# A change to a kernel

A Trainium2 kernel in raw Bass. Each change is traced through the code before it is run; then its result is given, and at the end why.

## The inputs

From the reference program:

~~~python
D_MODEL = 2048
BATCH = 1
SEQ = 256
DEPTH = 1
NSA_HEADS = 16
NSA_GROUPS = 4
NSA_HEADS_PER_GROUP = NSA_HEADS // NSA_GROUPS
NSA_HEAD_DIM = 64
NSA_ROPE_DIM = NSA_HEAD_DIM // 4
CMP_BLOCK = 32
CMP_STRIDE = 16
CMP_HIDDEN = 256
SEL_BLOCK = 64
SEL_TOPK = 16
WINDOW = 512
N_NSA_BRANCHES = 3
MLA_HEADS = 16
MLA_Q_RANK = 512
MLA_KV_RANK = 256
MLA_NOPE_DIM = 64
MLA_ROPE_DIM = 32
MLA_V_DIM = 64
PEER_HEADS = 8
PEER_N_KEYS = 128
PEER_N_EXPERTS = PEER_N_KEYS * PEER_N_KEYS
PEER_QUERY_DIM = 256
PEER_TOPK = 16
PEER_TOKEN_BLOCK = 128
N_BRANCHES = 2
ROPE_THETA = 500000.0
NORM_EPS = 1e-6
Q_BLOCK = 128
SEL_Q_BLOCK = 32
NEG_INF = -1e30
FORCE_BONUS = 1e4
IN_SIZES = (NSA_HEADS * NSA_HEAD_DIM,
            N_NSA_BRANCHES * 2 * NSA_GROUPS * NSA_HEAD_DIM,
            N_NSA_BRANCHES * NSA_HEADS,
            MLA_Q_RANK,
            MLA_KV_RANK,
            MLA_ROPE_DIM,
            N_BRANCHES * D_MODEL)
IN_COLS = sum(IN_SIZES)
~~~

The reference program's inputs, by name, type and shape:

~~~text
x: float32 [1, 256, 2048]
c: float32 [1, 2048]
positions: int32 [1, 256]
ada_w: float32 [1, 2048, 12288]
ada_b: float32 [1, 12288]
attn_pre_g: float32 [1, 2048]
attn_post_g: float32 [1, 2048]
w_in: float32 [1, 2048, 7504]
cmp_pe: float32 [1, 2, 32, 64]
cmp_w1: float32 [1, 2, 2048, 256]
cmp_b1: float32 [1, 2, 256]
cmp_w2: float32 [1, 2, 256, 64]
mla_q_norm_g: float32 [1, 512]
mla_w_q_up: float32 [1, 512, 1536]
mla_kv_norm_g: float32 [1, 256]
mla_w_kv_up: float32 [1, 256, 2048]
w_branch_nsa: float32 [1, 1024, 2048]
w_branch_mla: float32 [1, 1024, 2048]
w_out: float32 [1, 2048, 2048]
ffn_pre_g: float32 [1, 2048]
ffn_post_g: float32 [1, 2048]
peer_w_q: float32 [1, 2048, 2048]
peer_sub_keys: float32 [1, 8, 2, 128, 128]
peer_u: float32 [1, 16384, 2048]
peer_v: float32 [1, 16384, 2048]
~~~

## The kernel

This version passes the check below. Parts that the changes do not touch are left out, as marked.

~~~python
from contextlib import ExitStack
import numpy as np
import concourse.bass as bass
from concourse import mybir
ALU = mybir.AluOpType
ACT = mybir.ActivationFunctionType
AX_X = mybir.AxisListType.X
F32 = mybir.dt.float32
F32R = mybir.dt.float32r
I32 = mybir.dt.int32
U32 = mybir.dt.uint32
P = 128
D = 2048
SEQ = 256
NT = SEQ // P
KD = D // P
NC = 512
HEADS, GROUPS, HD = 16, 4, 64
# ... lines 19 to 22 left out
NCMP = (SEQ - CB) // CS + 1
# ... lines 24 to 34 left out
NSA_SCALE = HD ** -0.5
MLA_SCALE = MD ** -0.5
PH, NK, TOPK = 8, 128, 16
RING = 8
RING0 = 5
BATCH = 4
# ... lines 41 to 48 left out
class Chain:
    def __init__(self, eng, sem):
        self.eng, self.sem, self.n, self.i, self.step = eng, sem, 0, None, 0
    def did(self, ins):
        ins.then_inc(self.sem, 1)
        self.n += 1
        return ins
    def wait(self):
        self.eng.wait_ge(self.sem, self.n if self.i is None else self.i * self.step + self.n)
    def link(self, ins):
        self.did(ins)
        self.wait()
# ... lines 61 to 65 left out
def build(nc, x, c, positions, ada_w, ada_b, attn_pre_g, attn_post_g, w_in, cmp_pe, cmp_w1, cmp_b1, cmp_w2,
          mla_q_norm_g, mla_w_q_up, mla_kv_norm_g, mla_w_kv_up, w_branch_nsa, w_branch_mla, w_out,
          ffn_pre_g, ffn_post_g, peer_w_q, peer_sub_keys, peer_u, peer_v, out):
    mod_dram = nc.dram_tensor("mod_rows", [4, D], F32).ap()
# ... lines 70 to 79 left out
    with ExitStack() as ctx:
# ... lines 81 to 110 left out
        gates = at(o_g, NT, 2, D)
        x_tok = at(o_g, NT, D)
        X0 = at(o_g + 16 * KW, NT, D)
        ada_ring = at(o_e, ADA_SLOTS, D)
        mod_const = at(o_f, 3, KD)
        mod_cols = at(o_f + KW, 2, KD)
        acc = at(o_c, D)
# ... lines 118 to 155 left out
        merged = [at(o_a, D), at(o_e + 24 * KW, D)]
        mergedT = [at(o_a + 8 * KW, KD, P), at(o_f + 16 * KW, KD, P)]
        y, h2T = merged, mergedT
        X = [at(o_g, D), at(o_g + 16 * KW, D)]
        h2 = [at(o_g + 8 * KW, D), at(o_g + 24 * KW, D)]
        gate_a_row = [at(o_c, D), at(o_f + 24 * KW, D)]
        scale_f_row, shift_f_row = at(o_e, D), at(o_e + 8 * KW, D)
        ys = at(o_f + 8 * KW, D)
# ... lines 164 to 168 left out
        sk_raw = at(o_i, 2 * PH, P)
        skT = at(o_p + 19 * KW, 2 * PH, NK)
        ada_late = at(o_p + 19 * KW, D)
        scores = [at(o_i, PH, 2 * NK), at(o_e + 24 * KW, PH, 2 * NK)]
        gate_f_row = at(o_f + 8 * KW, D)
# ... lines 174 to 178 left out
        sq_junk = at(o_s, NC)
        early_u = [o_f, o_c, o_e, o_e + 8 * KW, o_a]
        early_v = [o_w + 8 * KW, o_w + 16 * KW, o_w + 24 * KW, o_w, o_a + 8 * KW]
        Urow0 = [at(o, D) for o in early_u]
        Vrow0 = [at(o, D) for o in early_v]
        first_free = (PH * TOPK) % RING0
        slots_u = [o_p, o_p + 8 * KW, o_p + 16 * KW] + early_u[first_free:] + early_u[:first_free]
        slots_v = [o_f + 16 * KW, o_f + 24 * KW, o_i] + early_v[first_free:] + early_v[:first_free]
        Urow = [at(o, D) for o in slots_u]
        slot_sem = [5, 6, 7] + [(first_free + i) % RING0 for i in range(RING0)]
        sem_base = [16 * len(range(i, PH * TOPK, RING0)) if i < RING0 else 0 for i in slot_sem]
        Vrow = [at(o, D) for o in slots_v]
# ... lines 191 to 216 left out
        ysq = sb("ysq", [P, NT, D // NC])
# ... lines 218 to 237 left out
        coef = sb("coef", [P, TOPK])
        PS = ctx.enter_context(nc.psum_tensor("PS", [P, 8, 512], F32))
        dve_done, pool_done = sem("dve_done"), sem("pool_done")
# ... lines 241 to 256 left out
        rope_ready, q_roped, kdup_ready, y_sum = sem("rope_ready"), sem("q_roped"), sem("kdup_ready"), sem("y_sum")
# ... lines 258 to 287 left out
        u_in = [sem(f"u_in{i}") for i in range(RING)]
        v_in = [sem(f"v_in{i}") for i in range(RING)]
        u0_free, v0_free = sem("u0_free"), sem("v0_free")
        u_free, v_free = sem("u_free"), sem("v_free")
        gelu_ready, coef_ready, diag_ready, y_ready = sem("gelu_ready"), sem("coef_ready"), sem("diag_ready"), sem("y_ready")
        y_scaled, sq_done = sem("y_scaled"), sem("sq_done")
        out_ready, out_stored = sem("out_ready"), sem("out_stored")
        MAIN = (2, 3, 4, 0, 1, 5)
        QTRS = D // NC
        STEPS = tuple((k, 2) for k in range(0, KD, 2))
# ... lines 298 to 301 left out
        for q, (k0, s) in enumerate(STEPS):
            early = s if q == len(STEPS) - 1 else s // 2
            FIRST += [(q, WIDE45, k0 + k) for k in range(s)] + [(q, WIDE23, k0 + k) for k in range(early)]
            FIRST += [(q, TAILS, k0 + k) for k in range(0, s, 2)] + [(q, WIDE23, k0 + k) for k in range(early, s)]
        FIRST_TILES = len(FIRST)
        def first_done(q, kind):
            return max(m + 1 for m, f in enumerate(FIRST) if f[0] == q and f[1] == kind)
        CH_QUP, CH_KVUP, CH_GATE = HEADS * MD // NC, HEADS * 2 * MN // NC, 8
        TAIL0 = len(MAIN) * NC
        TAIL = GM0 - TAIL0
        W_C3, W_C4, W_CMP, W_G0 = 40, 48, 56, 64
        W_QUP = W_G0 + 6 * 8
        W_KVUP = W_QUP + CH_QUP * 2
        W_G5 = W_KVUP + CH_KVUP
        W_BR = W_G5 + 2 * 8
        GATES = (0, 6, 1, 2, 3, 4, 5, 7)
        MIX = 3 * 4 * 8
        def w2_landed(i):
            return 16 * (len(range(i % W2SLOTS, W_BR + MIX, WSLOTS)) + i // W2SLOTS + 1)
        def gate_tile(c_):
            return W_G0 + 8 * c_ if c_ < 6 else W_G5 + 8 * (c_ - 6)
        TB_H = 8
        TURN_AT = (20, 22, 36, 38)
        Q_AT = ((73, 82, MIX, MIX + 2), (82, 88, MIX, MIX + 2))
        SC_AT = ((74, 85, MIX + 1, MIX + 3), (85, 91, MIX + 1, MIX + 3))
# ... lines 327 to 334 stand in the diff
        LAG = 4
        SLOTS = PH * TOPK + LAG
        FIRST1 = 5
        MIX1 = FIRST1 + 2 * UNITS + 8
        def unit_slot(n):
            return FIRST1 + (2 * n if n <= NSA_UNITS else 2 * n + 4)
        def head_slot(p, hh):
            return unit_slot(NSA_UNITS + p) - 2 + hh if p else FIRST1 + hh
        NORM = MIX1 + 63 // 2
        H2_SLOT = NORM + 7
        def mix_slot(i):
            if i < 64:
                return MIX1 + i // 2
            return H2_SLOT + 1 + (i - 64) // 2 if i < MIX else H2_SLOT + 17 + i - MIX
        TOPK_AT, GEXP_AT = (1, 4, 7, 10), 8
        V_BEFORE = {10: 0, 11: 0, 12: 0, 13: 1, 14: 2, 15: 2, 16: 2}
        DOTS_AT = {6: (6, 7, 8, 9), 7: (), 8: (10,), 9: (11,), 10: (12,), 11: (), 12: (13,), 13: ()}
        EARLY_V = (MIX, MIX + 1, MIX + 2)
        ROW0 = 2 * KD
        RMS_X, RMS_LAT, RMS_Y, RMS_X1, RMS_F = 0, 2, 6, 8, 10
        def first_acc(q):
            c0, n = q % 2 * 2 * NC, STEPS[q][1] * P
            return acc[:, c0:c0 + 2 * n]
        ADA_FIRST = [(q, j, 4 * 2 // s) for q, (k0, s) in enumerate(STEPS) for j in range(0, KD, 4 * 2 // s)]
# ... lines 359 to 370 left out
        def _(sp):
            for t in range(NT):
                sp.dma_start(X0[:, t, :], x_v[:, t, :]).then_inc(x_in, 16)
            def load(m, src, cols=NC):
                if m >= WSLOTS:
                    sp.wait_ge(w_used, m - WSLOTS + 1)
                sp.dma_start(wring[:, m % WSLOTS, :, 0:cols], src).then_inc(w_landed[m % WSLOTS], 16)
# ... lines 378 to 380 left out
            for m, (q, kind, k) in enumerate(FIRST):
                sp.wait_ge(ada_used, 1 + m * 4 // 5)
                if kind == TAILS:
                    load(m, win_v[:, k:k + 2, TAIL0:GM0], TAIL)
                else:
                    if m >= WSLOTS:
                        sp.wait_ge(w_used, m - WSLOTS + 1)
                    c0 = (MAIN[0] if kind == WIDE23 else MAIN[2]) * NC
                    sp.dma_start(wide[:, m % WSLOTS, :], win_v[:, k, c0:c0 + 2 * NC]).then_inc(w_landed[m % WSLOTS], 16)
            load_chunk(W_C3, MAIN[3] * NC)
            load_chunk(W_C4, MAIN[4] * NC)
            for k in range(8):
                m = W_CMP + k
                sp.wait_ge(w_used, m - WSLOTS + 1)
                sp.dma_start(w1ring[:, m % WSLOTS, :, :],
# ... lines 396 to 405 left out
            def mix_src(i):
                stage, half, k = i // 32, i // 16 % 2, i % 16
                cols = slice(half * 2 * NC, (half + 1) * 2 * NC)
# ... lines 409 to 411 left out
            def mod_row(dst, k, landed):
                sp.dma_start(dst, mod_dram[k, :].partition_broadcast(P)).then_inc(landed, 16)
            for i in range(MIX):
                m = W_BR + i
                sp.wait_ge(w_used, m - WSLOTS + 1)
                if QUERIES <= i < QUERIES + NARROW:
                    n, k = (i - QUERIES) // 8, 2 * ((i - QUERIES) % 8)
                    sp.dma_start(wring[:, m % WSLOTS, :, :], wpq_v[:, k:k + 2, n * NC:(n + 1) * NC]).then_inc(
                        w_landed[m % WSLOTS], 16)
                else:
                    sp.dma_start(wide[:, m % WSLOTS, :], mix_src(i)).then_inc(w_landed[m % WSLOTS], 16)
                if i == 7:
                    sp.wait_ge(ada_cols, len(STEPS) + 4)
                    sp.wait_ge(mod_stored, 16)
                    mod_row(gate_a_row[0], 0, row_in[0])
                if i == 15:
                    sp.wait_ge(mod_stored, 16 * 4)
                    sp.dma_start(sk_raw, peer_sub_keys.rearrange("l h s n d -> n (l h s) d")).then_inc(sk_in, 16)
                    mod_row(scale_f_row, 2, scale_in)
                if i == 23:
                    mod_row(shift_f_row, 1, shift_in)
                    sp.wait_ge(weighed, UNITS)
                    sp.dma_start(shift_k[0:4, :, :], mod_dram[1, :].rearrange("(a b d) -> b a d", a=4, b=4)).then_inc(shift_in, 16)
                if i == 39:
                    sp.wait_ge(merged_ready, 4)
                    sp.dma_start(X[0], x_v[:, 0, :]).then_inc(x2_in[0], 16)
            sp.wait_ge(weighed, 2 * UNITS)
            sp.dma_start(mod_rows[0:16, :], mod_dram[0:4, :].rearrange("k (n c) -> (k n) c", n=4)).then_inc(row_in[1], 16)
            for i in range(MIX):
                if i >= W2SLOTS:
                    sp.wait_ge(w2_used, i - W2SLOTS + 1)
                sp.dma_start(wide2[:, i % W2SLOTS, :], mix_src(i)).then_inc(w_landed[i % W2SLOTS], 16)
                if i == 39:
# ... lines 445 to 450 stand in the diff
                sp.wait_ge(out_ready, k + 2)
                sp.dma_start(out_v[:, 1, cols], X[1][:, cols]).then_inc(out_stored, 16)
            sp.wait_ge(out_stored, 16 * (1 + D // NC))
        @block.gpsimd
        def _(pool):
            ch = Chain(pool, pool_done)
            def ada_first(n):
                if n >= ADA_SLOTS:
                    pool.wait_ge(ada_used, n - ADA_SLOTS + 1)
                q, j, rows_ = ADA_FIRST[n]
                k0, s = STEPS[q]
                place = ada_ring[:, n % ADA_SLOTS, :].rearrange("p (j s n) -> p j s n", j=rows_, s=2)
                for seg in range(2):
                    c0 = seg * D + k0 * P
                    pool.dma_start(place[:, :, seg, :], ada_v[:, j:j + rows_, c0:c0 + s * P]).then_inc(
                        ada_in[n % ADA_SLOTS], 16)
            def ada_row(r):
                seg, j = 2 + r // KD, r % KD
                if r == ADA_NSA + 2:
                    pool.wait_ge(lat_act, 2)
                    pool.wait_ge(lat_dve, 1)
                elif r > ADA_NSA + 2:
# ... lines 473 to 475 left out
                pool.dma_start(ada_place(r), ada_v[:, j, seg * D:(seg + 1) * D]).then_inc(
# ... lines 477 to 483 left out
            ch.n = 5
            ch.wait()
# ... lines 486 to 498 left out
            def twice(dst, src, ready):
                for copy in range(2):
                    pool.tensor_copy(dst[:, :, copy, :], src.rearrange("p (g d) -> p g d", g=GROUPS)).then_inc(ready, 1)
# ... lines 502 to 525 left out
            ch.did(pool.memset(vz, 0.0))
            ch.did(pool.memset(vcz, 0.0))
# ... lines 528 to 531 left out
            ch.wait()
            for b in range(2):
                ch.did(pool.tensor_copy(vz[:, b, :, HD:2 * HD],
                                        v_keep[:, 0, b, :].rearrange("p (g d) -> p g d", g=GROUPS)))
            for odd in range(2):
                half = slice(HD * odd, HD * odd + HD)
                ch.wait()
                for b in range(2):
                    ch.did(pool.memset(kz[half, b, :, 1 - odd, :], 0.0))
                    ch.did(pool.tensor_copy(kz[half, b, :, odd, :], kT[half, b, :, 0:P]))
            for j in range(4):
                rows32, odd = slice(32 * j, 32 * j + 32), j % 2
                ch.wait()
                ins = pool.tensor_copy(vcz[rows32, :, j // 2, HD * odd:HD * odd + HD], vc[rows32, :, :])
                ch.did(ins) if j < 3 else ins.then_inc(vkeep_ready, 1)
            for r in range(KD + 8, 4 * KD):
                ada_row(r)
            def take(u, now):
                pool.wait_ge(idx_ready, u + 1)
                pool.sem_inc(pool_passed, 1)
                pool.tensor_copy(idx_now[:, now, :], idx_next[:, :]).then_inc(idx_taken, 1)
                pool.wait_ge(idx_taken, u + 2)
                pool.sem_inc(pool_passed, 1)
# ... lines 555 to 557 left out
            def u_row0(i):
# ... lines 559 to 563 left out
                elif i == 0:
                    pool.wait_ge(merged_ready, 4)
                elif i == 1:
                    pool.wait_ge(y_mul, 4)
                elif i == 4:
# ... lines 569 to 572 left out
            def v_row0(i):
                if i >= RING0:
                    pool.wait_ge(v0_free, i - RING0 + 1)
# ... lines 576 to 579 left out
            for i in range(PH * TOPK):
# ... lines 581 to 584 left out
            def batch(r, now, b, tab, first):
                ring, free, landed = (Urow, u_free, u_in) if tab is u_tab else (Vrow, v_free, v_in)
                if not first or b >= 2:
                    pool.wait_ge(free, r * TOPK + ((b + 1) * BATCH - RING))
                pool.sem_inc(pool_passed, 1)
                for e in range(b * BATCH, (b + 1) * BATCH):
                    if first and 3 <= e < RING:
                        pool.wait_ge(u0_free if tab is u_tab else v0_free, PH * TOPK - RING + e + 1)
                    fetch(tab, ring[e % RING], now, e, landed[slot_sem[e % RING]])
                    if first and tab is u_tab and e < RING0:
                        v_row0(PH * TOPK - RING0 + e)
            ORDER = ((u_tab, 0), (u_tab, 1), (v_tab, 0), (u_tab, 2), (v_tab, 1), (u_tab, 3), (v_tab, 2), (v_tab, 3))
            LAST_ORDER = ORDER[:5] + ((v_tab, 2), (u_tab, 3), (v_tab, 3))
            def unit(r, now, first=False, last=False):
                take(r + PH, now)
                if first:
                    pool.wait_ge(w2_used, MIX)
                    pool.wait_ge(sc_in, 8)
                for tab, b in LAST_ORDER if last else ORDER:
                    batch(r, now, b, tab, first)
            unit(0, 0, first=True)
            with pool.Fori(0, PH // 2 - 1) as i:
                for k in range(2):
# ... lines 608 to 617 stand in the diff
                act.dma_start(ccol[:, :], c.rearrange("o (p j) -> (o p) j", p=P)).then_inc(c_in, 16)
            with nc.allow_non_contiguous_dma("a few hundred words"):
                act.dma_start(pos_i[:, :], positions.rearrange("o (t p) -> p (o t)", p=P)).then_inc(small_in, 16)
            act.dma_start(cmp_rows[0:32, :], cmp_pe.rearrange("l s (i e) d -> (l s i) (e d)", e=2)).then_inc(small_in, 16)
            act.dma_start(cmp_rows[32:32 + 2 * KD, :], ada_b[0, 0:2 * D].rearrange("(k n) -> k n", n=P)).then_inc(small_in, 16)
            act.dma_start(cmp_rows[32 + 2 * KD:32 + 3 * KD, :],
                          attn_pre_g.rearrange("l (k n) -> (l k) n", n=P)).then_inc(small_in, 16)
            act.wait_ge(c_in, 16)
            nc.scalar.activation(csil[:, :], ccol[:, :], ACT.Silu).then_inc(silu_ready, 1)
            def root(n, col, cnt):
                act.wait_ge(msq_ready, n)
                nc.scalar.activation(rstd[:, col:col + cnt], msq[:, col:col + cnt], ACT.Sqrt).then_inc(root_ready, 1)
            act.wait_ge(x_in, 16 * NT)
            act.wait_ge(idx_taken, 1)
            act.wait_ge(rows_set, 3)
            for t in range(NT):
                ins = nc.scalar.activation(x_tok[:, t, :], X0[:, t, :], ACT.Square, scale=float(D) ** -0.5,
                                           accum_out=msq[:, RMS_X + t:RMS_X + t + 1])
            ins.then_inc(msq_ready, 1)
            act.wait_ge(msq_ready, 1)
            nc.scalar.activation(rstd[:, RMS_X:RMS_X + NT], msq[:, RMS_X:RMS_X + NT], ACT.Sqrt, bias=eps[:, 0:1]).then_inc(
                root_ready, 1)
            act.wait_ge(xr_ready, 1)
            for t in range(NT):
                nc.scalar.activation(x_tok[:, t, :], X0[:, t, :], ACT.Copy, scale=rstd[:, t:t + 1]).then_inc(xn_ready, 1)
            for n, (q, t) in enumerate(TURNS):
# ... lines 644 to 666 left out
            def part_copy(q, kind):
                act.wait_ge(w_used, first_done(q, kind))
                cols = slice(0, NC) if kind == WIDE45 else slice(NC, NC + TAIL)
# ... lines 670 to 689 left out
            for k in range(4):
                act.dma_start(mod_bias[k:P:32, :],
                              ada_b[0, (2 + k) * D:(3 + k) * D].rearrange("(k n) -> k n", k=4)).then_inc(modrow_in, 16)
# ... lines 693 to 725 left out
            nc.scalar.activation(csc, csc, ACT.Exp, scale=NSA_SCALE).then_inc(cexp_ready, 1)
# ... lines 727 to 735 left out
            def softmax_exp(t, n):
                r, K = n % 2, (t + 1) * P
                act.wait_ge(nmax_ready, t * UNITS + n + 1)
                for hh in range(2):
                    part = s_prob[t][:, r, hh * K:(hh + 1) * K]
                    ins = nc.scalar.activation(part, part, ACT.Exp, bias=nmax[:, r, hh:hh + 1],
                                               scale=NSA_SCALE if n < NSA_UNITS else MLA_SCALE,
                                               accum_out=ssum[:, r, hh:hh + 1])
# ... lines 744 to 815 left out
            def y_square(t, n):
# ... lines 817 to 822 left out
                nc.scalar.activation(sq_y, PS[:, 4 + n, :], ACT.Square, scale=float(D) ** -0.5,
                                     accum_out=sums[:, 0, n:n + 1]).then_inc(y_sq, 1)
            def gated_square(n):
                act.wait_ge(y_mul, n + 1)
                act.wait_ge(y_sq, n + 1)
                nc.scalar.activation(sq_y, y[0][:, n * NC:(n + 1) * NC], ACT.Square, scale=float(D) ** -0.5,
                                     accum_out=sums[:, 1, n:n + 1]).then_inc(y_gsq, 1)
# ... lines 830 to 847 left out
            def fetch(src):
                nc.scalar.copy(sst.rearrange("p s n -> p (s n)"), src).then_inc(sst_ready, 1)
            def gate_exp(u):
                act.wait_ge(top_ready, u + 1)
                nc.scalar.activation(gate_e[:, :], top[:, 2, :], ACT.Exp, bias=gate_s[:, 0:1],
                                     accum_out=gate_s[:, 1:2]).then_inc(gexp_ready, 1)
# ... lines 854 to 872 left out
            def diags(cols):
                for e in cols:
                    nc.scalar.activation(diag[e % 8], ident[:, :], ACT.Copy, scale=coef[:, e:e + 1]).then_inc(diag_ready, 1)
            def dots_activated(b):
                cols = slice(b % 4 * BATCH, b % 4 * BATCH + BATCH)
                act.wait_ge(u0_free, (b + 1) * BATCH)
                nc.scalar.activation(act_g[:, cols], dots[:, cols], ACT.Gelu_apprx_tanh).then_inc(gelu_ready, 1)
            for n in range(4):
                if n == 2:
# ... lines 882 to 886 left out
                    diags(range(BATCH))
# ... lines 888 to 912 left out
            def second_projections(s):
                for half in range(2):
                    if s == mix_slot(4 * half):
                        gate_row_out(half, gate_a_row[1], half + 1)
                    if s == mix_slot(GATE_F_AT[half]):
                        gate_row_out(half, gate_f_row, half + 3)
# ... lines 919 to 931 left out
                if s == NORM + 3:
                    act.wait_ge(x1_ready[1], 1)
                    nc.scalar.activation(h2[1], X[1], ACT.Square, scale=float(D) ** -0.5,
                                         accum_out=msq[:, RMS_X1:RMS_X1 + 1]).then_inc(norm_in, 1)
                if s == NORM + 5:
                    root(6, RMS_X1, 1)
                if s == H2_SLOT:
                    for g in range(4):
                        h2_out(1, g)
            for s in range(SLOTS):
                u, b = s // TOPK, s // BATCH
                if s % TOPK == 0 and 0 < u < PH:
                    act.wait_ge(idx_ready, u + 1)
                    if u == 1:
                        act.wait_ge(sc_out, 4)
                    if u + 1 == PH:
                        act.wait_ge(sc_out, 5)
                    fetch(scores[(u + 1) // PH][:, (u + 1) % PH, :])
                if s % BATCH == 0 and b > 1:
                    act.wait_ge(coef_ready, b)
                    if b > 2:
                        act.wait_ge(v0_free, (b - 2) * BATCH)
                    diags(range((b - 1) % 4 * BATCH, (b - 1) % 4 * BATCH + BATCH))
                if s < MIX1:
                    second_attention(s)
                second_projections(s)
                if s % TOPK == GEXP_AT and u < PH:
# ... lines 959 to 975 stand in the diff
                    act.wait_ge(idx_ready, r + (PH + 1))
                    if first:
                        act.wait_ge(sc_out, 8)
                    fetch(scores[1][:, 1, :] if first else scores[1][:, bass.ds(r + 1, 1), :].rearrange("p a n -> p (a n)"))
                for b in range(TOPK // BATCH):
                    cols = slice(b * BATCH, (b + 1) * BATCH)
                    act.wait_ge(u_free, r * TOPK + (b + 1) * BATCH)
                    nc.scalar.activation(act_g[:, cols], dots[:, cols], ACT.Gelu_apprx_tanh).then_inc(gelu_ready, 1)
                    if b == 2 and not last:
                        gate_exp(r + (PH + 1))
                    if first and b < 2:
                        act.wait_ge(v0_free, PH * TOPK - RING + (b + 1) * BATCH)
# ... lines 988 to 996 stand in the diff
            with act.Fori(0, PH - 2) as r:
# ... lines 998 to 1004 stand in the diff
            def tile_ready(m):
                pe.wait_ge(w_landed[m % WSLOTS], 16 * (m // WSLOTS + 1))
            def products(bank, m, w, k, lhs, ktiles, cols=NC):
                kk = 2 * w + k
                for t in range(NT):
                    ins = nc.tensor.matmul(PS[:, bank + t, 0:cols], lhs[:, kk, t * P:(t + 1) * P],
                                           wring[:, m % WSLOTS, k, 0:cols], start=(kk == 0), stop=(kk == ktiles - 1))
                return ins
            def chunk(bank, m, lhs, ktiles, cols=NC, part=None):
                for w in part or range(ktiles // 2):
                    tile_ready(m + w)
                    for k in range(2):
                        ins = products(bank, m + w, w, k, lhs, ktiles, cols)
                    ins.then_inc(w_used, 1)
            def column_sums(k):
                pe.wait_ge(ada_used, ROW0 + KD * (k + 1))
                if k:
                    pe.wait_ge(mod_ready, k)
                for n in range(4):
                    ins = nc.tensor.matmul(PS[32 * n:32 * n + 32, MOD_BANK[k], :], ones[:, 0:32], acc[:, n * NC:(n + 1) * NC],
                                           start=True, stop=True)
                ins.then_inc(ada_cols, 1)
            pe.wait_ge(consts, 7)
            pe.wait_ge(pool_done, 5)
            for n, (q, t) in enumerate(TURNS):
# ... lines 1030 to 1049 left out
            for q, (kq, s) in enumerate(STEPS):
                for m, (_, kind, k0) in enumerate(FIRST):
# ... lines 1052 to 1061 left out
                    for t in range(NT):
# ... lines 1063 to 1070 left out
                        elif ahead and s == 2:
# ... lines 1072 to 1102 left out
            for h in range(2):
                for s in range(2):
                    rows60 = slice(64 * s, 64 * s + GROUPS * NCMP)
# ... lines 1106 to 1181 left out
            def score(t, n):
# ... lines 1183 to 1188 left out
                for hh in range(2):
# ... lines 1190 to 1194 left out
                    if n < NSA_UNITS:
                        g, odd = n // 4, n // 2 % 2
                        half = slice(HD * odd, HD * odd + HD)
# ... lines 1198 to 1213 left out
            def weigh(t, n):
# ... lines 1215 to 1227 left out
                elif n < NSA_UNITS:
# ... lines 1229 to 1231 left out
                    for hh in range(2):
                        head = slice(32 * (odd + 2 * hh), 32 * (odd + 2 * hh) + 32)
# ... lines 1234 to 1380 left out
            def mix(t, i):
# ... lines 1382 to 1402 left out
                if stage == 0:
                    a, lhs, first, last = i // 8, oT[t], k % 8 == 0, k % 8 == 7
                else:
                    a, lhs, first, last = 2 + i // 16, mergedT[t] if stage == 1 else h2T[t], k == 0, k == 15
# ... lines 1407 to 1428 left out
                for b in range(2):
                    ins = nc.tensor.matmul(PS[:, 4 + a % 2 * 2 + b, :], lhs[:, k, :], tile[:, b * NC:(b + 1) * NC],
                                           start=first, stop=last)
# ... lines 1432 to 1459 left out
            def v_row0(i):
                pe.wait_ge(v_in[i % RING0], 16 * (i // RING0 + 1))
                pe.wait_ge(diag_ready, i + 1)
# ... lines 1463 to 1465 left out
                ins.then_inc(v0_free, 1)
# ... lines 1467 to 1486 left out
            for s in range(SLOTS):
                if s < MIX1:
                    second_attention(s)
                if s == MIX1:
                    pe.wait_ge(o_out, 2 * OUTS)
                for i in range(MIX + 4):
                    if mix_slot(i) == s:
                        if i in (0, 4):
                            gate_row(i // 4)
                        if i in GATE_F_AT:
                            pe.wait_ge(mtr_out, 8)
                            gate_row(GATE_F_AT.index(i), 3)
                        if i == 48:
                            pe.wait_ge(row_out, 4)
                        mix(1, i)
                if s == NORM + 4:
                    pe.wait_ge(y_mul, 8)
                    ffn_row(2)
                if s == NORM + 6:
                    pe.wait_ge(row_out, 5)
                    ffn_row(1)
                if s == H2_SLOT:
                    pe.wait_ge(h2_ready[1], 1)
                    for g in range(4):
                        turn_h2(g)
# ... lines 1512 to 1524 stand in the diff
            pe.wait_ge(sc_out, 8)
            unit(0, first=True)
            with pe.Fori(0, PH - 2) as r:
                unit(r + 1)
            unit(PH - 1, last=True)
        @block.vector
        def _(dve):
            v = nc.vector
            ch = Chain(dve, dve_done)
            link = ch.link
            v.memset(mod_gain, 1.0).then_inc(rows_set, 1)
            v.memset(mod_bias, 0.0).then_inc(rows_set, 1)
            v.memset(rstd[:, 0:1], 0.0).then_inc(idx_taken, 1)
            def mean_square(col, src, junk):
                return v.tensor_tensor_reduce(junk, src, src, 1.0 / src.shape[-1], EPS, ALU.mult, ALU.add,
                                              msq[:, col:col + 1])
            def inverse_root(n, col, cnt):
                dve.wait_ge(root_ready, n)
                link(v.reciprocal(rstd[:, col:col + cnt], rstd[:, col:col + cnt]))
            v.memset(eps[:, :], EPS).then_inc(rows_set, 1)
            def x_scales():
                dve.wait_ge(root_ready, 1)
                v.reciprocal(rstd[:, RMS_X:RMS_X + NT], rstd[:, RMS_X:RMS_X + NT]).then_inc(xr_ready, 1)
            dve.wait_ge(silu_ready, 1)
            def modulate(q):
# ... lines 1550 to 1553 left out
                cols, c0 = slice(k0, k0 + s), 2 * k0
                dve.wait_ge(ada_cols, q + 1)
                ch.did(v.tensor_tensor(mod_cols[:, 0, cols], PS[:, 6, c0:c0 + s], mod_const[:, 0, cols], ALU.add))
# ... lines 1557 to 1565 left out
            for n, (q, j0, rows_) in enumerate(ADA_FIRST):
# ... lines 1567 to 1571 left out
                for k in range(rows_):
                    j, w = j0 + k, ada_ring[:, n % ADA_SLOTS, k * wid:(k + 1) * wid]
                    if j:
                        if k == 0:
                            dve.wait_ge(ada_used, n)
                        else:
                            ch.wait()
# ... lines 1579 to 1582 left out
                    ch.did(ins) if k < rows_ - 1 else ins.then_inc(ada_used, 1)
# ... lines 1584 to 1597 left out
            for k in range(16):
                f = float(np.float32(500000.0) ** np.float32(-k * (2.0 / MROPE)))
# ... lines 1600 to 1607 left out
            link(v.tensor_scalar(ang[:, 1, :], ang[:, 0, :], float(np.pi / 2), None, ALU.add))
            link(v.tensor_scalar(ang[:, 2, :], ang[:, 1, :], float(np.pi), -float(TWO_PI), ALU.is_gt, ALU.mult))
# ... lines 1610 to 1633 left out
            def rope(c0, heads, done):
                for t in range(NT):
                    src = proj[:, t, c0:c0 + heads * HD].rearrange("p (h d) -> p h d", d=HD)
                    sin = sincos[:, 0, t, 0:16:2].unsqueeze(1).to_broadcast([P, heads, H8])
                    cos = sincos[:, 1, t, 0:16:2].unsqueeze(1).to_broadcast([P, heads, H8])
                    ins = rotate(src[:, :, 0:H8], src[:, :, H8:NROPE], [ropeT[:, k, t, 0:heads, :] for k in range(4)], sin, cos)
# ... lines 1640 to 1690 left out
            for s in range(2):
                rows60 = slice(64 * s, 64 * s + GROUPS * NCMP)
# ... lines 1693 to 1697 left out
            for h in range(2):
                src = PS[:, 7, h * P:h * P + GROUPS * NCMP].rearrange("p (g b) -> p g b", g=GROUPS)
                for copy in range(4):
                    ins = v.tensor_copy(cmpHrep[:, h, :, copy, 0:NCMP], src)
# ... lines 1702 to 1706 left out
            for odd in range(2):
                half = slice(HD * odd, HD * odd + HD)
# ... lines 1709 to 1730 left out
            for n, (c0, cnt) in enumerate(((CQ0, MQ), (CKV0, MKV))):
                for t in range(NT):
                    link(mean_square(RMS_LAT + 2 * n + t, proj[:, t, c0:c0 + cnt], lat_junk[:, 0:cnt]))
            dve.sem_inc(msq_ready, 1)
# ... lines 1735 to 1743 left out
            for n, (c0, cnt, g_row) in enumerate(((CQ0, MQ, qg_row), (CKV0, MKV, kvg_row))):
# ... lines 1745 to 1764 left out
            def mask_max(t, n):
# ... lines 1766 to 1769 left out
                dve.sem_inc(dve_passed, 1)
# ... lines 1771 to 1817 left out
            def merge(t, a):
# ... lines 1819 to 1823 left out
                for k in range(2):
                    cols = slice((2 * half + k) * NC, (2 * half + k + 1) * NC)
# ... lines 1826 to 1828 left out
                if b:
                    dve.wait_ge(br_out, 4 * t + a + 1)
                    for k in range(2):
                        cols = slice((2 * half + k) * NC, (2 * half + k + 1) * NC)
                        v.tensor_tensor(merged[t][:, cols], merged[t][:, cols], mtmp[:, k, :], ALU.add).then_inc(merged_ready, 1)
            def y_gated(t, n):
                cols = slice(n * NC, (n + 1) * NC)
# ... lines 1836 to 1841 left out
            def cross(n):
                cols = slice(n * NC, (n + 1) * NC)
                dve.wait_ge(y_mul, n + 1)
                link(v.tensor_tensor_reduce(cross_junk, X[0][:, cols], y[0][:, cols], 1.0 / D, 0.0, ALU.mult, ALU.add,
                                            sums[:, 2, n:n + 1]))
            def scaled(n):
                cols = slice(n * NC, (n + 1) * NC)
                ch.did(v.tensor_tensor(ys[:, cols], y[0][:, cols], scale_f_row[:, cols], ALU.mult))
# ... lines 1850 to 1855 left out
            ch.did(v.tensor_tensor(h2[0], X[0], scale_f_row, ALU.mult))
# ... lines 1857 to 1874 left out
            def h2_part(g):
                cols = slice(g * NC, (g + 1) * NC)
# ... lines 1877 to 1885 left out
            ch.wait()
            h2_part(2)
            ch.wait()
# ... lines 1889 to 1897 left out
            def settled():
                ch.wait()
                dve.sem_inc(dve_passed, 1)
            def top16(row, values, work):
                ch.did(v.max(top[:, row, 0:8], values))
                settled()
                v.max_index(topi[:, row, 0:8], top[:, row, 0:8], values)
                ch.did(v.match_replace(work, top[:, row, 0:8], values, -3e38))
                settled()
                ch.did(v.max(top[:, row, 8:16], work))
                settled()
                ch.did(v.max_index(topi[:, row, 8:16], top[:, row, 8:16], work))
                settled()
            def topk_parts(u):
                def halves(s):
                    if s == 0:
                        dve.wait_ge(idx_taken, u + 1)
                        dve.wait_ge(sst_ready, u + 1)
                        dve.sem_inc(dve_passed, 1)
                    top16(s, sst[:, s, :], stmp[:, 0:NK])
                def candidates():
                    link(v.tensor_tensor(cand, top[:, 0, :].unsqueeze(2).to_broadcast([P, TOPK, TOPK]),
                                         top[:, 1, :].unsqueeze(1).to_broadcast([P, TOPK, TOPK]), ALU.add))
                    dve.sem_inc(dve_passed, 1)
                    top16(2, cand.rearrange("p a b -> p (a b)"), stmp)
                    v.tensor_scalar(gate_s[:, 0:1], top[:, 2, 0:1], -1.0, None, ALU.mult).then_inc(top_ready, 1)
                def experts():
                    ch.did(v.tensor_scalar(ab_u[:, 0, :], topi[:, 2, :], 4, None, ALU.logical_shift_right))
                    ch.did(v.tensor_scalar(ab_u[:, 1, :], topi[:, 2, :], TOPK - 1, None, ALU.bitwise_and))
                    link(v.tensor_copy(topf[:, :, :], topi[:, 0:2, :]))
                    link(v.tensor_copy(ab_f[:, :, :], ab_u[:, :, :]))
                    link(v.tensor_tensor(onehot, ab_f[:, :, :].unsqueeze(3).to_broadcast([P, 2, TOPK, TOPK]),
                                         iota_f[:, :].unsqueeze(1).unsqueeze(1).to_broadcast([P, 2, TOPK, TOPK]),
                                         ALU.is_equal))
                    link(v.tensor_tensor(onehot, onehot, topf[:, :, :].unsqueeze(2).to_broadcast([P, 2, TOPK, TOPK]),
                                         ALU.mult))
                    link(v.tensor_reduce(i12[:, :, :], onehot, AX_X, ALU.add))
                    v.scalar_tensor_tensor(out=idx_next[:, :], in0=i12[:, 0, :], scalar=float(NK), in1=i12[:, 1, :],
                                           op0=ALU.mult, op1=ALU.add).then_inc(idx_ready, 1)
                    dve.wait_ge(gexp_ready, u + 1)
                    link(v.reciprocal(gate_s[:, 2:3], gate_s[:, 1:2]))
                    link(v.tensor_scalar(gate_next[:, :], gate_e[:, :], gate_s[:, 2:3], None, ALU.mult))
                return [lambda: halves(0), lambda: halves(1), candidates, experts]
            TOPK_STEPS = 22
            def coefs(u, b):
                cols = slice(b * BATCH, (b + 1) * BATCH)
                dve.wait_ge(gelu_ready, u * 4 + (b + 1))
                v.tensor_tensor(coef[:, cols], act_g[:, cols], gate_now[:, cols], ALU.mult).then_inc(coef_ready, 1)
# ... lines 1946 to 1958 stand in the diff
                                ALU.add).then_inc(msq_ready, 1)
                inverse_root(7 + t, RMS_F + t, 1)
# ... lines 1961 to 1968 stand in the diff
                yt = PS[:, 4 * t:4 * t + 4, :].rearrange("p a b -> p (a b)")
                link(v.scalar_tensor_tensor(out=yt, in0=yt, scalar=rstd[:, RMS_F + t:RMS_F + t + 1], in1=gate_f_row,
                                            op0=ALU.mult, op1=ALU.mult))
                v.tensor_tensor(X[t], X[t], yt, ALU.add).then_inc(out_ready, 1)
            for part in topk_parts(0):
                part()
            def second_attention(s):
                for n in range(UNITS):
                    if s == unit_slot(n) + 1:
                        mask_max(1, n)
                    if s == unit_slot(n) + 2:
                        normalise(1, n)
            def second_projections(s):
                for n in range(4):
                    if s == mix_slot(8 * n + 7):
                        merge(1, n)
                    if s == mix_slot(47 + 16 * (n // 2)):
                        y_gated(1, n)
                if s == NORM + 1:
                    dve.wait_ge(y_sq, 8)
                    link(v.tensor_reduce(msq[:, RMS_Y:RMS_Y + 1], sums[:, 0, :], AX_X, ALU.add))
                    v.tensor_scalar(msq[:, RMS_Y:RMS_Y + 1], msq[:, RMS_Y:RMS_Y + 1], EPS, None, ALU.add).then_inc(msq_ready, 1)
# ... lines 1991 to 2008 left out
            def coefs(u, b):
                cols = slice(b * BATCH, (b + 1) * BATCH)
                dve.wait_ge(gelu_ready, u * 4 + (b + 1))
                v.tensor_tensor(coef[:, cols], act_g[:, cols], gate_now[:, cols], ALU.mult).then_inc(coef_ready, 1)
            def dot0(i):
                dve.wait_ge(u_in[i % RING0], 16 * (i // RING0 + 1))
                row = Urow0[i % RING0]
                v.tensor_tensor_reduce(row, row, h2[0], 1.0, 0.0, ALU.mult, ALU.add,
                                       dots[:, i % TOPK:i % TOPK + 1]).then_inc(u0_free, 1)
            for s in range(SLOTS):
                u, e = s // TOPK, s % TOPK
                if u < PH:
# ... lines 2021 to 2029 left out
                second_projections(s)
                if u < PH:
                    if e in TOPK_AT:
                        parts[TOPK_AT.index(e)]()
                    if e % BATCH == BATCH - 1:
                        coefs(u, e // BATCH)
            def batch(r, b):
                for e in range(b * BATCH, (b + 1) * BATCH):
                    dve.wait_ge(u_in[slot_sem[e % RING]], r * 32 + (sem_base[e % RING] + 16 * (e // RING + 1)))
                    row = Urow[e % RING]
                    v.tensor_tensor_reduce(row, row, h2[1], 1.0, 0.0, ALU.mult, ALU.add,
                                           dots[:, e:e + 1]).then_inc(u_free, 1)
            def unit(r, first=False, last=False):
                if first:
                    dve.wait_ge(coef_ready, PH * 4)
                link(v.tensor_copy(gate_now[:, :], gate_next[:, :]))
                parts = [] if last else topk_parts(r + (PH + 1))
                for b in range(TOPK // BATCH):
                    batch(r, b)
                    if parts:
                        parts[b]()
                    coefs(r + PH, b)
                    if first and b == 2:
# ... lines 2053 to 2065 stand in the diff
                unit(r + 1)
                ch.leave(PH - 2)
            unit(PH - 1, last=True)
            finish(1)
_INS = ["x", "c", "positions", "ada_w", "ada_b", "attn_pre_g", "attn_post_g", "w_in", "cmp_pe", "cmp_w1", "cmp_b1",
        "cmp_w2", "mla_q_norm_g", "mla_w_q_up", "mla_kv_norm_g", "mla_w_kv_up", "w_branch_nsa", "w_branch_mla", "w_out",
        "ffn_pre_g", "ffn_post_g", "peer_w_q", "peer_sub_keys", "peer_u", "peer_v"]
def kernel(**inputs):
    import numpy as _np
    import concourse.bacc as _bacc
    from concourse import mybir as _mybir
    from concourse.bass_utils import run_bass_kernel_spmd as _run
    nc = _bacc.Bacc("TRN2", target_bir_lowering=False, num_devices=1)
    arrays, args = {}, []
    for name in _INS:
        a = _np.ascontiguousarray(inputs[name])
        arrays[f"in_{name}_dram"] = a
        args.append(nc.dram_tensor(f"in_{name}_dram", a.shape, _mybir.dt.from_np(a.dtype), kind="ExternalInput").ap())
    out = nc.dram_tensor("out_0_dram", (1, SEQ, D), _mybir.dt.float32, kind="ExternalOutput").ap()
    build(nc, *args, out)
    r = _run(nc, [arrays], core_ids=[0])
    return r.results[0]["out_0_dram"]
~~~

## The check

Each version is built for the chip and then run in the instruction-level simulator with its race detector on. The run must end, and the outputs must be finite and agree with the reference within bounds. A version can fail by a data race, a semaphore race, a deadlock, NaN or inf, wrong values, a read of memory that it has not written, or a refusal by the build. The simulator fills memory that was never written with NaN and refuses most reads of bytes that still belong to an earlier tile.

## Change 1, to the kernel above

~~~diff
--- before.py
+++ after.py
@@ -327,8 +327,7 @@
         QUERIES, NARROW = 64, 16
         GATE_F_AT = (40, 44)
         LAST_OUT = 4
-        LAST_PE, LAST_DVE = tuple(range(TOPK - 3)) + (TOPK - 1,), (TOPK - 3, TOPK - 2)
-        POOL_GATED = 3
+        SHARED, HALF = TOPK - BATCH, D // 2
         NSA_UNITS = PAIRS * 2
         UNITS = NSA_UNITS + PAIRS
         OUTS = GROUPS + PAIRS
@@ -445,6 +444,7 @@
                     sp.wait_ge(merged_ready, 8)
                     sp.dma_start(X[1], x_v[:, 1, :]).then_inc(x2_in[1], 16)
             sp.wait_ge(out_ready, 1)
+            sp.wait_ge(v_free, (PH - 1) * TOPK + SHARED + 1)
             sp.dma_start(out_v[:, 0, :], X[0]).then_inc(out_stored, 16)
             for k in range(D // NC):
                 cols = slice(k * NC, (k + 1) * NC)
@@ -608,10 +608,10 @@
                     unit(i * 2 + 1 + k, 1 - k)
             unit(PH - 1, 1, last=True)
             pool.wait_ge(row_out, 4)
-            for k in range(POOL_GATED):
+            for k in range(2, 4):
                 cols = slice(k * NC, (k + 1) * NC)
-                pool.wait_ge(y_sum, k + 1)
-                pool.tensor_tensor(Urow[2][:, cols], Urow[0][:, cols], gate_f_row[:, cols], ALU.mult).then_inc(y_scaled, 1)
+                pool.wait_ge(y_sum, k - 1)
+                pool.tensor_tensor(Urow[2][:, cols], Urow[1][:, cols], gate_f_row[:, cols], ALU.mult).then_inc(y_scaled, 1)
         @block.scalar
         def _(act):
             with nc.allow_non_contiguous_dma("a few hundred words"):
@@ -959,17 +959,24 @@
                     gate_exp(u + 1)
                 if s % BATCH == BATCH - 1 and b and u < PH:
                     dots_activated(b)
-            def e_squares(t):
-                if t == 0:
-                    act.wait_ge(v0_free, PH * TOPK)
-                for k in range(D // NC):
-                    if t:
-                        act.wait_ge(y_sum, k + 1)
-                    if 4 * t + k:
-                        act.wait_ge(sq_done, 4 * t + k)
-                    nc.scalar.activation(sq_junk, Urow[0][:, k * NC:(k + 1) * NC] if t else PS[:, k, :], ACT.Square, scale=float(D) ** -0.5,
-                                         accum_out=ysq[:, t, k:k + 1]).then_inc(sq_done, 1)
-                act.wait_ge(sq_done, 4 * t + 4)
+            def e_square(n, src, t, k):
+                if n:
+                    act.wait_ge(sq_done, n)
+                nc.scalar.activation(sq_junk, src, ACT.Square, scale=float(D) ** -0.5,
+                                     accum_out=ysq[:, t, k:k + 1]).then_inc(sq_done, 1)
+            def first_squares():
+                act.wait_ge(v0_free, PH * TOPK)
+                for k in range(4):
+                    e_square(k, PS[:, k, :], 0, k)
+                act.wait_ge(sq_done, 4)
+                act.sem_inc(y_ready, 1)
+            def last_squares():
+                act.wait_ge(y_sum, 1)
+                e_square(4, Urow[1][:, HALF:HALF + NC], 1, 2)
+                for k in range(2):
+                    act.wait_ge(v_free, PH * TOPK + k)
+                    e_square(5 + k, PS[:, 4 + k, :], 1, k)
+                act.wait_ge(sq_done, 7)
                 act.sem_inc(y_ready, 1)
             def unit(r, first=False, last=False):
                 if not last:
@@ -988,9 +995,9 @@
                     else:
                         act.wait_ge(v_free, r * TOPK + ((b + 1) * BATCH - RING))
                     act.wait_ge(coef_ready, r * 4 + (PH * 4 + b + 1))
-                    diags([e for e in range(b * BATCH, (b + 1) * BATCH) if not last or e in LAST_PE])
+                    diags(range(b * BATCH, (b + 1) * BATCH))
                     if first and b == 1:
-                        e_squares(0)
+                        first_squares()
                     if first and b == 2:
                         root(7, RMS_F, 1)
             unit(0, first=True)
@@ -998,7 +1005,7 @@
                 unit(r + 1)
             unit(PH - 1, last=True)
             nc.scalar.activation(msq[:, 15:16], eps[:, :], ACT.Sqrt)
-            e_squares(1)
+            last_squares()
             root(8, RMS_F + 1, 1)
         @block.tensor
         def _(pe):
@@ -1512,13 +1519,13 @@
                 if s >= LAG + len(EARLY_V):
                     v_row0(s - LAG)
             def unit(r, first=False, last=False):
-                for n, e in enumerate(LAST_PE if last else range(TOPK)):
+                for e in range(TOPK):
                     pe.wait_ge(v_in[slot_sem[e % RING]], r * 32 + (sem_base[e % RING] + 16 * (e // RING + 1)))
-                    pe.wait_ge(diag_ready, r * TOPK + (PH * TOPK + n + 1))
-                    for k in range(4):
+                    pe.wait_ge(diag_ready, r * TOPK + (PH * TOPK + e + 1))
+                    for k in range(2 if last and e >= SHARED else 4):
                         ins = nc.tensor.matmul(PS[:, 4 + k, :], diag[e % 8], Vrow[e % RING][:, k * NC:(k + 1) * NC],
                                                start=(first and e == 0), stop=False, skip_group_check=True)
-                        if last and e == LAST_PE[-1] and k < 3:
+                        if last and e == TOPK - 1 and k == 0:
                             ins.then_inc(v_free, 1)
                     ins.then_inc(v_free, 1)
             pe.wait_ge(q_nat, 8)
@@ -1946,13 +1953,14 @@
             def finish(t):
                 dve.wait_ge(row_out, 4)
                 if t:
-                    for k in range(D // NC):
+                    dve.wait_ge(y_sum, 2)
+                    ch.did(v.tensor_tensor_reduce(Urow[0][:, 3 * NC:], Urow[1][:, 3 * NC:], Urow[1][:, 3 * NC:], 1.0 / D, 0.0,
+                                                  ALU.mult, ALU.add, ysq[:, 1, 3:4]))
+                    for k in range(2):
                         cols = slice(k * NC, (k + 1) * NC)
-                        dve.wait_ge(v_free, (PH - 1) * TOPK + len(LAST_PE) + k)
-                        v.tensor_tensor(Urow[0][:, cols], PS[:, 4 + k, :], Urow[1][:, cols], ALU.add).then_inc(y_sum, 1)
-                    dve.wait_ge(y_sum, D // NC)
-                    ch.did(v.tensor_tensor(Urow[2][:, POOL_GATED * NC:], Urow[0][:, POOL_GATED * NC:],
-                                           gate_f_row[:, POOL_GATED * NC:], ALU.mult))
+                        dve.wait_ge(v_free, PH * TOPK + k)
+                        ch.did(v.tensor_tensor(Urow[2][:, cols], PS[:, 4 + k, :], gate_f_row[:, cols], ALU.mult))
+                    ch.wait()
                 dve.wait_ge(y_ready, t + 1)
                 link(v.tensor_reduce(msq[:, RMS_F + t:RMS_F + t + 1], ysq[:, t, :], AX_X, ALU.add))
                 v.tensor_scalar(msq[:, RMS_F + t:RMS_F + t + 1], msq[:, RMS_F + t:RMS_F + t + 1], EPS, None,
@@ -1961,8 +1969,8 @@
                 if t:
                     for k in range(D // NC):
                         cols = slice(k * NC, (k + 1) * NC)
-                        if k < POOL_GATED:
-                            dve.wait_ge(y_scaled, k + 1)
+                        if k >= 2:
+                            dve.wait_ge(y_scaled, k - 1)
                         v.scalar_tensor_tensor(out=X[1][:, cols], in0=Urow[2][:, cols], scalar=rstd[:, RMS_F + 1:RMS_F + 2],
                                                in1=X[1][:, cols], op0=ALU.mult, op1=ALU.add).then_inc(out_ready, 1)
                     return
@@ -2053,13 +2061,21 @@
                         finish(0)
                 dve.wait_ge(coef_ready, (r + PH) * 4 + 4)
                 if last:
-                    for e in LAST_DVE:
+                    dve.wait_ge(v_free, (PH - 1) * TOPK + SHARED)
+                    for e in range(SHARED, TOPK):
                         dve.wait_ge(v_in[slot_sem[e % RING]], r * 32 + (sem_base[e % RING] + 16 * (e // RING + 1)))
-                        if e == LAST_DVE[0]:
-                            link(v.tensor_scalar(Urow[1], Vrow[e % RING], coef[:, e:e + 1], None, ALU.mult))
+                        row, so_far = Vrow[e % RING], Urow[1]
+                        if e == SHARED:
+                            link(v.scalar_tensor_tensor(out=so_far[:, HALF:], in0=row[:, HALF:], scalar=coef[:, e:e + 1],
+                                                        in1=PS[:, 6:8, :].rearrange("p a b -> p (a b)"), op0=ALU.mult, op1=ALU.add))
+                        elif e < TOPK - 1:
+                            link(v.scalar_tensor_tensor(out=so_far[:, HALF:], in0=row[:, HALF:], scalar=coef[:, e:e + 1],
+                                                        in1=so_far[:, HALF:], op0=ALU.mult, op1=ALU.add))
                         else:
-                            link(v.scalar_tensor_tensor(out=Urow[1], in0=Vrow[e % RING], scalar=coef[:, e:e + 1], in1=Urow[1],
-                                                        op0=ALU.mult, op1=ALU.add))
+                            for k in range(2, 4):
+                                cols = slice(k * NC, (k + 1) * NC)
+                                v.scalar_tensor_tensor(out=so_far[:, cols], in0=row[:, cols], scalar=coef[:, e:e + 1],
+                                                       in1=so_far[:, cols], op0=ALU.mult, op1=ALU.add).then_inc(y_sum, 1)
             unit(0, first=True)
             with dve.Fori(0, PH - 2) as r:
                 ch.enter(r, TOPK_STEPS + 1)
~~~

### Trace

1. Hunks in order.
 - Constants: `SHARED, HALF = TOPK - BATCH, D // 2` gives 12 and 1024; `LAST_PE`, `LAST_DVE` and `POOL_GATED` go.
 - sp: adds a wait on `v_free` of 7*16+12+1 = 125 before the X[0] store.
 - Pool: scales columns 2 and 3 from `Urow[1]` into `Urow[2]`, waiting `y_sum` 1 and 2, raising `y_scaled`.
 - ACT: `e_squares` splits into `first_squares` (banks 0-3) and `last_squares` (`Urow[1]` column 2, PSUM banks 4 and 5). `diags` covers all 16 in the last unit.
 - PE: the last unit runs e=0..15, with e>=12 only on banks 4 and 5. There is an extra `v_free` at e=15, k=0.
 - DVE `finish(1)`: squares column 3 with `ysq[:, 1, 3:4]` and gates banks 4 and 5 directly.
 - DVE last unit: accumulates the upper half of rows 12..15 on top of banks 6 and 7.

2. Counting `v_free`. Each unit before the last adds 16, so the last starts at 112. After e=11 it is 124, after e=12 125, after e=14 127. At e=15, k=0 makes 128 and the final k=1 makes 129. DVE waits 112+12 = 124, which means every matmul of e=0..11, banks 6 and 7 included, is complete. ACT and DVE wait `PH * TOPK + k`, that is 128 for bank 4 and 129 for bank 5. MATMULs complete in program order, so each count names the right matmul. The sp wait of 125 is below the final 129.

3. Do the diagonals match? PE now waits `r * TOPK + (PH * TOPK + e + 1)`: with r=7, e=15 this is 112+128+16 = 256. ACT issues 128 for the first token tile and 16 for each of 8 units, 256 in all, since the filter is gone. The ring `diag[e % 8]` for e=12..15 reuses entries 4..7. ACT waits `v_free` 112+(16-8) = 120 first, so e=4..7 have been consumed. No entry is overwritten early.

4. Is there a wait cycle? DVE holds at `coef_ready` (7+8)*4+4 = 64, after its own last `coefs`. PE needs diagonals, which need only coefficients and earlier `v_free`. ACT reaches `last_squares` after issuing all diagonals. DVE then needs 124, which does not depend on `y_sum`. Pool's fetches in the last unit wait at most for 120. sp waits for 125 with nothing waiting on `out_stored` except sp. No cycle forms.

5. DVE against PE in PSUM. DVE reads `PS[:, 6:8, :]` at e=12 while PE may be writing e=12..15. `range(2 if last and e >= SHARED else 4)` keeps those writes in banks 4 and 5, so the engines are in different banks. The instruction has one PSUM tensor input, an SBUF row of 1024 and a `[P,1]` scalar. The two-bank operand has 2*512 = 1024 elements, matching `HALF:`. The Trainium skill's page on PSUM allows VectorE at most one PSUM tensor, and that holds here.

6. Rows read by DVE. e=12..15 use `Vrow` slots 4..7, and each is guarded by `v_in` at `r * 32 + sem_base + 32`, the same expression PE uses. No later fetch targets those slots; PE and DVE both only read them.

7. Who else owns `Urow[1]`? Its last fetch is e=9 of the final unit, and the DVE dot product rewrites it. `coefs` for batch 2 waits `gelu_ready`, which follows `u_free` for e=8..11, so that write has completed. e=12 writes the upper half, and e=13 and 14 update it through `link`. e=15 writes columns 2 and 3 separately, each raising `y_sum`. Every later read of `Urow[1]` lies in columns 2 or 3, so the unwritten lower half is never taken as a sum.

8. `y_sum` reaches 2. Pool waits 1 for column 2 and 2 for column 3. ACT waits 1 and reads `HALF:HALF + NC` = 1024..1535, column 2. DVE waits 2 before squaring `3 * NC:`. The old waits on 3 and 4 disappear with the removed hunks, so none is left above the total.

9. Sums of squares. ACT uses `sq_done` 4 to enter, then 5 and 6, and waits 7 before `y_ready` becomes 2; `first_squares` supplied 4. Slots `ysq[:, 1, 2]`, 0 and 1 come from ACT and slot 3 from DVE with scale 1/D, the same factor as ACT's squared `D ** -0.5`. `ch.wait()` covers slot 3 and `y_ready` covers the others before `tensor_reduce`. All four are written and equally scaled.

10. Gating. DVE writes `Urow[2]` columns 0 and 1, Pool columns 2 and 3. The scratch output in `Urow[0]` column 3 has no other user now. The last reads wait `y_scaled` 1 and 2 for k=2 and 3, and `ch.wait()` for k=0 and 1. Pool touches SBUF only. `Urow[2]` held e=10, finished before `y_sum` 1 by the same `gelu_ready` chain. No overlap is found.

11. ACT and DVE on banks 4 and 5. `e_square(5 + k, PS[:, 4 + k, :], 1, k)` and `v.tensor_tensor(Urow[2][:, cols], PS[:, 4 + k, :], ...)` both wait only for 128+k, so nothing orders the two reads of one bank. The Trainium skill's PSUM page says two engines on one bank and quadrant collide on silicon even when both only read. Is this a data race in the check? Neither side writes: PE finished bank 4 at 128 and bank 5 at 129, and no later instruction writes either. Memory order therefore has no conflicting write and values cannot change. Whether the simulator also reports read-with-read bank sharing is not shown; the bank-conflict reading remains the open risk.

12. The sp store. X[0] is complete at `out_ready` 1 from `finish(0)`; the extra wait only delays it. The final count 16*(1+4) is unchanged.

13. Weighing. Counts, ring reuse, rows and scales all close. The riskiest new access is the DVE read of banks 6 and 7 during PE's last four rows, closed by the wait for 124 and the two-bank `range`. The simultaneous reads of banks 4 and 5 are a hazard on silicon but not a read-write race; if anything fails, that bank conflict is met first. The expected result is a pass, with that reservation.

Verdict before the run: it passes the check (chance of passing: 64 in 100).

### Result

The version failed with a data race.

~~~text
PsumBankConflict: PSUM bank conflict (core 0): Activation READ(PS) and the earlier DVE READ(PS) both use PSUM bank 4, partitions 0-31, and nothing orders them: the earlier instruction is DVE instruction #1922 and engine Activation is only synchronized with DVE instructions through #1918.
Prior Instruction I-10485 : DVE TensorTensor wait:S[v_free]>=128 out=[dt.float32@arena_set+16384:[[50432, 128], [1, 512]]] in=[dt.float32@PS_set+2048:[[4096, 128], [1, 512]], dt.float32@arena_set+37632:[[50432, 128], [1, 512]]] op=AluOpType.mult  update:S[dve_done]++1
Current Instruction I-3960 : ACT Activation wait:S[sq_done]>=5 out=[dt.float32@arena_set+47872:[[50432, 128], [1, 512]], dt.float32@ysq_set+4:[[8, 128], [1, 1]]] in=[dt.float32@PS_set+2048:[[4096, 128], [1, 512]], 0, 0.02209708691207961, 0] func=ActivationFunctionType.Square  update:S[sq_done]++1
~~~

## Trying a fix

Step 11 found this: the Activation's `e_square(5, ...)`, waiting `sq_done` 5, and DVE instruction #1922, waiting `v_free` 128, both read bank 4 unordered; bank 5 has the same slip. DVE needs each square's completion before gating that bank; `sq_done` 6 and 7 already count these.

~~~diff
--- before.py
+++ after.py
@@ -1960,4 +1960,5 @@
                         cols = slice(k * NC, (k + 1) * NC)
                         dve.wait_ge(v_free, PH * TOPK + k)
+                        dve.wait_ge(sq_done, 6 + k)
                         ch.did(v.tensor_tensor(Urow[2][:, cols], PS[:, 4 + k, :], gate_f_row[:, cols], ALU.mult))
                     ch.wait()
~~~

The first four squares and column 2 make `sq_done` 5; banks 4 and 5 make it 6 and 7, so each DVE read follows ACT's read of that bank. ACT needs only `y_sum` 1, raised before `finish(1)`, and `v_free`, so no cycle forms. ACT on bank 5 beside DVE on bank 4 is allowed. The remaining risk is a second fault in the tail that the early stop hid. Chance of passing: 88 in 100.

The patched version passed the check.

The run confirms that making DVE wait for `sq_done` 6 and 7 before banks 4 and 5 clears the conflict, and that the forecast's second fault in the tail did not appear; the patched version was not run on a chip. The patch cures the fault. It gives up each gating product's start on `v_free` alone beside ACT's square of that bank, and leaves DVE's `v_free` wait redundant. The rest of the change stays.

## Why change 1 failed

The deciding rule is that two engines may not access one PSUM bank and quadrant at the same time, two reads included. It comes from the message and from the Trainium skill's page on PSUM. Before the change only DVE read these banks in `finish(1)`, and ACT squared the SBUF copy in `Urow[0]` after `y_sum`. A chip would be harmed too if the reads overlap: the skill page measures an error status and wrong data in colliding reads. The chip case is not run.

The trace in hindsight. Step 11 went wrong in its weighing. It found the pair, wrote "nothing orders the two reads of one bank" and cited the collision rule, then set it aside with "Neither side writes" and "values cannot change", keeping it only as "the open risk". That leaned on the ordinary read-write race rule, though the check as printed says "a data race" and does not limit that to accesses with a write. It also contradicts the page it cited, which says colliding readers mostly get wrong data. The two printed waits on `PH * TOPK + k`, with no `sq_done` wait on DVE, were enough to decide.

Step 13 repeated the error. It ranked the DVE read of banks 6 and 7 as riskiest, although step 5 had closed it, and still expected a pass. It was right that this bank conflict would be met first. The counts hold on recount: 124, 125, 128 and 129 for `v_free`, 256 for `diag_ready`, 7 for `sq_done`. The patched version keeps all of them and adds only the order between the two readers.

To carry over. When a change lets a second engine read a PSUM bank directly instead of an SBUF copy, check that a semaphore orders the two engines wherever they share a bank and a 32-partition quadrant, even if both only read. Waiting on the same producer count does not order them against each other.
